# A change to a kernel

A Trainium2 kernel in raw Bass. Each change is traced through the code before it is run; then its result is given, and at the end why.

## The inputs

From the reference program:

~~~python
D_MODEL = 1024
BATCH = 1
SEQ = 256
DEPTH = 2
N_MIXERS = 2
N_CONV_LAYERS = (DEPTH + 1) // 2
N_POOL_LAYERS = DEPTH // 2
CONV_WIDTH = 3
POOL_WINDOWS = (2, 4, 8, 16)
N_POOL_GROUPS = len(POOL_WINDOWS)
POOL_GROUP_W = D_MODEL // N_POOL_GROUPS
N_KEYS = 128
N_EXPERTS = N_KEYS * N_KEYS
PEER_HEADS = 8
PEER_TOPK = 16
D_QUERY = 256
D_HALF = D_QUERY // 2
TOK_CHUNK = 128
N_MOD = 6
EPS = 1e-6
kernel_name = "hybrid_shortconv_pool_peer_adaln"
_drawn_inputs = setup_inputs
def setup_inputs(seed: int = 0) -> dict:
    key = jax.random.key(seed)
    ks = jax.random.split(key, 20)
    D = D_MODEL
    nrm = lambda k, shape, s: jax.random.normal(k, shape, jnp.float32) * s
    inv = D ** -0.5
    return {
        "x": nrm(ks[0], (BATCH, SEQ, D), 1.0),
        "c": nrm(ks[1], (BATCH, D), 1.0),
        "norm1_g": 1.0 + nrm(ks[2], (DEPTH, D), 0.05),
        "norm2_g": 1.0 + nrm(ks[3], (DEPTH, D), 0.05),
        "w_mod": nrm(ks[4], (DEPTH, D, N_MOD * D), 0.5 * inv),
        "b_mod": nrm(ks[5], (DEPTH, N_MOD * D), 0.02),
        "conv_w_in": nrm(ks[6], (N_CONV_LAYERS, D, 3 * D), inv),
        "conv_w": nrm(ks[7], (N_CONV_LAYERS, CONV_WIDTH, D), CONV_WIDTH ** -0.5),
        "conv_w_out": nrm(ks[8], (N_CONV_LAYERS, D, D), inv),
        "pool_w_in": nrm(ks[9], (N_POOL_LAYERS, D, D), inv),
        "pool_w_grp": nrm(ks[10], (N_POOL_LAYERS, N_POOL_GROUPS, POOL_GROUP_W, POOL_GROUP_W), POOL_GROUP_W ** -0.5),
        "pool_scale": 1.0 + nrm(ks[11], (N_POOL_LAYERS, D), 0.1),
        "pool_w_out": nrm(ks[12], (N_POOL_LAYERS, D, D), inv),
        "peer_w_q": nrm(ks[13], (DEPTH, D, PEER_HEADS * D_QUERY), inv),
        "peer_k1": nrm(ks[14], (DEPTH, N_KEYS, D_HALF), D_HALF ** -0.5),
        "peer_k2": nrm(ks[15], (DEPTH, N_KEYS, D_HALF), D_HALF ** -0.5),
        "peer_u": nrm(ks[16], (DEPTH, N_EXPERTS, D), inv),
        "peer_v": nrm(ks[17], (DEPTH, N_EXPERTS, D), 0.5),
        "final_g": 1.0 + nrm(ks[18], (D,), 0.05),
    }
def setup_inputs(seed=0):
    import zlib
    import numpy as np
    out = dict(_drawn_inputs(seed))
    spreads = {}
    factors = {}
    for name, (base, spread) in spreads.items():
        noise = np.random.default_rng([zlib.crc32(name.encode()), seed]).standard_normal(out[name].shape)
        drawn = base * np.exp(spread * noise) if base else spread * noise
        out[name] = __import__('jax').numpy.asarray(drawn.astype(out[name].dtype))
    for name, factor in factors.items():
        out[name] = (out[name] * factor).astype(out[name].dtype)
    return out
~~~

## The kernel

This version passes the check below. Parts that the changes do not touch are left out, as marked.

~~~python
from contextlib import ExitStack
import concourse.bass as bass
from concourse import mybir
F32 = mybir.dt.float32
F32R = mybir.dt.float32r
BF16 = mybir.dt.bfloat16
U32 = mybir.dt.uint32
ALU = mybir.AluOpType
ACT = mybir.ActivationFunctionType
AX_X = mybir.AxisListType.X
P = 128
D = 1024
DC = D // P
T = 256
TC = T // P
LAYERS = 2
NEXT = 5
MODS = 6
HEADS = 8
KEYS = 128
TOPK = 16
HALF = KEYS // 2
EPS = 1e-6
RING = 4
AHEAD = 3
WINDOWS = (16, 8, 4, 2)
PAD = max(WINDOWS)
TAPS = 3
SETS = HALF // 2
SET = T // SETS
PAIRS = SET // 2
TURN = 76
FIRST_SET = 80
PARTS = 3
LOWEST = -3.0e38
C_C, C_N1, C_N2 = 0, 8, 24
C_BM = 40
C_CW = C_BM + LAYERS * MODS * DC
C_PS = C_CW + TAPS * DC
C_FG = C_PS + DC
C_IOTA = C_FG + DC
C_EYE = C_IOTA + P
C_CNT = C_EYE + P
SMALL = C_CNT + len(WINDOWS) * PAD
HEAD = [(1, 0, 1), (1, 1, 1), (1, 2, 2), (1, 4, 2), (1, 6, 2), (0, 0, 2), (0, 2, 2), (0, 4, 2), (0, 6, 1), (0, 7, 1)]
STREAM = [[("conv_in", 24), ("conv_out", 8), ("query", 16), ("up", KEYS), ("down", KEYS)],
          [("pool_in", 8), ("pool_group", 4), ("pool_out", 8), ("query", 16), ("up", KEYS), ("down", KEYS)]]
def places():
    at, n = {}, 0
    for layer, runs in enumerate(STREAM):
        for name, tiles in runs:
            at[layer, name] = n
            n += tiles
    return at, n
class Steps:
    def __init__(self, eng, sem):
        self.eng, self.sem, self.n = eng, sem, 0
    def did(self, ins):
        ins.then_inc(self.sem, 1)
        self.n += 1
        return self.n
    def need(self, value):
        self.eng.wait_ge(self.sem, value)
    def link(self, ins):
        self.need(self.did(ins))
def program(nc, small, x_in, k_t, w_mod, conv_in, conv_out, query, up, down, pool_in, pool_group, pool_out,
            x_spill, out):
    AT, TILES = places()
    tiles_of = {("conv_in", 0): conv_in, ("conv_out", 0): conv_out, ("pool_in", 1): pool_in,
                ("pool_group", 1): pool_group, ("pool_out", 1): pool_out}
    for layer in range(LAYERS):
        for name, src in (("query", query), ("up", up), ("down", down)):
            tiles_of[name, layer] = src[layer]
    with ExitStack() as ctx:
        def sb(name, shape, dt):
            return ctx.enter_context(nc.sbuf_tensor(name, shape, dt))
        def sem(name):
            return ctx.enter_context(nc.semaphore(name))
        A = sb("acts", [P, KEYS * T], F32)
        raw = sb("raw", [P, RING, D], F32)
        high = [sb(f"high{s}", [P, DC, P], F32R) for s in range(RING)]
        low = [sb(f"low{s}", [P, DC, P], F32R) for s in range(RING)]
        mov_h = sb("mov_h", [P, DC, T], F32R)
        mov_l = sb("mov_l", [P, DC, T], F32R)
        sm = sb("sm", [P, SMALL], F32)
        mod = sb("mod", [P, MODS * DC], F32)
# ... lines 87 to 98 left out
        gate_rest = hot2[:].rearrange("p a b c d -> p (a b c d)").bitcast(F32)[:, 0:T]
        iota = sm[:, C_IOTA:C_IOTA + KEYS].bitcast(BF16).rearrange("p (n two) -> p n two", two=2)
        eye = sm[:, C_EYE:C_EYE + P]
        def part(a, n):
            return A[:, a:a + n]
        X = part(0, DC * T).rearrange("p (c t) -> p c t", c=DC)
        mtile = part(2048, 2 * D).rearrange("p (s n) -> p s n", s=2)
        ntile = part(10240, NEXT * D).rearrange("p (s n) -> p s n", s=NEXT)
        macc = part(4096, MODS * D).rearrange("p (m n) -> p m n", m=MODS)
        keys = part(15360, 2 * P).rearrange("p (s n) -> p s n", s=2)
        B0 = HALF * T
        mhead = part(B0, 2 * DC * D).rearrange("p (m k n) -> p m k n", m=2, k=DC)
        xr = part(13312, DC * T).rearrange("p (c t) -> p c t", c=DC)
        SQ0 = 11264
        sq = part(SQ0, DC * T).rearrange("p (c t) -> p c t", c=DC)
        sd = part(10240, TC)
        rstd = part(10240 + TC, TC)
        total = part(10240 + 3 * T, T)
        diag = part(10240 + 2 * TC, T).rearrange("p (c t) -> p c t", c=TC)
        vp = part(B0, 2 * (T + 2)).rearrange("p (s t) -> p s t", s=2)
        cs = part(B0 + 1024, 2 * T).rearrange("p (s t) -> p s t", s=2)
        cv = part(B0 + 1536, 3 * T).rearrange("p (s t) -> p s t", s=3)
        Z = part(B0 + 2560, DC * T).rearrange("p (c t) -> p c t", c=DC)
        UP = part(B0 + 4864, DC * (PAD + T)).rearrange("p (c t) -> p c t", c=DC)
        W1 = part(B0 + 7168, 2 * (PAD + T)).rearrange("p (c t) -> p c t", c=2)
        W2 = part(B0 + 7936, 2 * (PAD + T)).rearrange("p (c t) -> p c t", c=2)
        WS = part(B0 + 8704, 2 * PAD).rearrange("p (c t) -> p c t", c=2)
        ROWS = TC * HEADS
        B1 = TURN * T
        Q = part(B1, 2 * HEADS * T).rearrange("p (n t) -> p n t", n=2 * HEADS)
        S = part(B1 + 4096, ROWS * 2 * KEYS)
        EQ = part(B1 + 8192, 2 * 2 * TOPK * TOPK)
        o = B1 + 9216
        SC = part(o, T)
        FL = part(o + 256, T).bitcast(U32)
        IDX = part(o + 512, 2 * T).bitcast(U32)
        AB = part(o + 1024, 4 * TOPK).bitcast(U32)
        EX = part(o + 1088, 2 * T)
        GT = part(o + 1600, T)
        SUM = part(o + 1856, ROWS)
        RS = part(o + 1872, ROWS)
        twice = hot2[:, 0, 0]
        v16 = part(o + 1888, 4 * TOPK).rearrange("p (r s n) -> p r s n", r=2, s=2)
        s3 = part(o + 1952, 4 * KEYS).rearrange("p (r s n) -> p r s n", r=2, s=2)
        cand = part(o + 2464, 2 * TOPK * TOPK).rearrange("p (r n) -> p r n", r=2)
        cand2 = part(o + 2976, 2 * TOPK * TOPK).rearrange("p (r n) -> p r n", r=2)
        def psum(name, n):
            return ctx.enter_context(nc.psum_tensor(name, [P, n, 512], F32))
        ps = psum("ps", 2)
        gp = psum("gp", 2)
        acc = psum("acc", 4)
        raw_full = [sem(f"raw_full{s}") for s in range(RING)]
        high_ready = sem("high_ready")
        low_ready = sem("low_ready")
        product = sem("product")
        evac_dve = sem("evac_dve")
        evac_act = sem("evac_act")
        small_in, x_in_s, keys_in = sem("small_in"), sem("x_in_s"), sem("keys_in")
        mhead_in = [sem(f"mhead_in{n}") for n in range(len(HEAD))]
        mtile_in = [sem(f"mtile_in{n}") for n in range(2)]
        shift2_in = [sem(f"shift2_in{n}") for n in range(2)]
        shift2_used = sem("shift2_used")
        mtile_used = sem("mtile_used")
        next_in = [sem(f"next_in{n}") for n in range(NEXT)]
        next_used = sem("next_used")
        macc_done = sem("macc_done")
        msum_done = sem("msum_done")
        mod_taken = sem("mod_taken")
        const_ready = sem("const_ready")
        cexp = sem("cexp")
        x_ready = sem("x_ready")
        warmed = sem("warmed")
        sq_done, stat_done, sd_done = sem("sq_done"), sem("stat_done"), sem("sd_done")
        xr_done, mh_done, ml_done = sem("xr_done"), sem("mh_done"), sem("ml_done")
        z_ready = sem("z_ready")
        score_done, score_out = sem("score_done"), sem("score_out")
        soft_in, soft_exp = sem("soft_in"), sem("soft_exp")
        pick_done, turned, turned_out = sem("pick_done"), sem("turned"), sem("turned_out")
        hot1_ready = sem("hot1_ready")
        scattered, weighted = sem("scattered"), sem("weighted")
        wh_ready, wl_ready = sem("wh_ready"), sem("wl_ready")
        spilled, reloaded = sem("spilled"), sem("reloaded")
        acc_done = sem("acc_done")
        step = sem("step")
        diag_done, spread_done = sem("diag_done"), sem("spread_done")
        total_done = sem("total_done")
        stored = sem("stored")
        def tile_row(s):
            return raw[:, s]
        def flat(t):
            return t[:].rearrange("p a b -> p (a b)")
        block = ctx.enter_context(nc.Block())
        @block.sync
        def _(sp):
            sp.sem_inc(mtile_used, 2)
            sp.sem_inc(next_used, NEXT)
            sp.dma_start(sm[:], small).then_inc(small_in, 16)
            def load(layer, name, j, s):
                n0 = AT[layer, name]
                static = isinstance(j, int)
                if not (static and n0 + j < RING):
                    sp.wait_ge(low_ready, j + (n0 - RING + 1))
                src = tiles_of[name, layer]
                src = src[j] if static else src[bass.ds(j, 1)].rearrange("a p n -> (a p) n")
                sp.dma_start(tile_row(s), src).then_inc(raw_full[s], 16)
            def load_mod(layer, m, k, t, slot):
                sp.wait_ge(mtile_used, t + 1)
                sp.dma_start(mtile[:, slot], w_mod[layer, k * P:(k + 1) * P, m * D:(m + 1) * D]
                             ).then_inc(mtile_in[slot], 16)
            for n, (m, k, ks) in enumerate(HEAD):
                if n == 2:
                    sp.dma_start(A[:, 0:DC * T], x_in).then_inc(x_in_s, 16)
                if n == len(HEAD) - 2:
                    load(0, "conv_in", 0, 0)
                sp.dma_start(mhead[:, m, k:k + ks],
                             w_mod[0, k * P:(k + ks) * P, m * D:(m + 1) * D].rearrange("(k p) n -> p k n", p=P)
                             ).then_inc(mhead_in[n], 16)
            mods = [(m, k) for k in range(DC) for m in (2, 4)]
            behind = [3 + 3 * (u // 2) + 2 * (u % 2) for u in range(2 * DC)]
            shift2 = {10: 0, 18: 1, 24: 2, 25: 3, 27: 4, 28: 5, 30: 6, 31: 7}
            for t in range(1, 32):
                if t < 24:
                    load(0, "conv_in", t, t % RING)
                elif t < 32:
                    load(0, "conv_out", t - 24, t % RING)
                for u in range(2 * DC):
# ... lines 225 to 233 left out
            def run(layer, name, tiles, first=0):
                with sp.Fori(0, tiles // RING) as i:
                    for s in range(RING):
                        load(layer, name, i * RING + (first + s), s)
            for layer in range(LAYERS):
# ... lines 239 to 242 left out
                with sp.Fori(0, 16 // RING) as i:
                    for s in range(RING):
                        load(layer, "query", i * RING + s, s)
                        if s % 2:
                            sp.wait_ge(mtile_used, i * 2 + ((2 + layer) * DC + s // 2 + 1))
                            w = w_mod[layer, :, 5 * D:6 * D].rearrange("(k p) n -> k p n", p=P)
                            sp.dma_start(mtile[:, s // 2], w[bass.ds(i * 2 + s // 2, 1)].rearrange("a p n -> (a p) n")
                                         ).then_inc(mtile_in[s // 2], 16)
                run(layer, "up", KEYS)
                run(layer, "down", HALF)
                for q in range(RING):
# ... lines 254 to 257 left out
                if layer == 1:
                    run(1, "down", HALF - RING, HALF + RING)
                else:
                    sp.dma_start(keys, k_t[1]).then_inc(keys_in, 16)
                    def next_mod(i, q):
                        sp.wait_ge(next_used, i * NEXT + (q + 1))
                        w = w_mod[1, :, q * D:(q + 1) * D].rearrange("(k p) n -> k p n", p=P)
                        sp.dma_start(ntile[:, q], w[bass.ds(i, 1)].rearrange("a p n -> (a p) n")
                                     ).then_inc(next_in[q], 16)
# ... lines 267 to 277 left out
            for n in range(4):
                sp.wait_ge(xr_done, 4 * DC + 2 * n + 2)
                sp.dma_start(out[:, 2 * n * T:(2 * n + 2) * T],
                             A[:, B0 + 2 * n * T:B0 + (2 * n + 2) * T]).then_inc(stored, 16)
            sp.wait_ge(stored, 4 * 16)
        @block.gpsimd
        def _(pool):
            nc.gpsimd.memset(ones[:], 1.0).then_inc(const_ready, 1)
            nc.gpsimd.memset(eps[:], EPS).then_inc(const_ready, 1)
            nc.gpsimd.memset(zeros[:], 0.0).then_inc(const_ready, 1)
            nc.gpsimd.memset(macc[:, 2:MODS].rearrange("p m n -> p (m n)"), 0.0).then_inc(const_ready, 1)
        @block.scalar
        def _(act):
            act.sem_inc(evac_act, 2)
            act.sem_inc(evac_dve, 2)
            def round_tile(n, s):
                act.wait_ge(product, n + 1)
                nc.scalar.activation(flat(high[s]), tile_row(s), ACT.Copy).then_inc(high_ready, 1)
            def arrived(k, s):
                act.wait_ge(raw_full[s], k * 16)
            def ahead(i, n0, s):
                t = s + AHEAD
                arrived(i + (n0 // RING + t // RING + 1), t % RING)
                round_tile(i * RING + (n0 + t), t % RING)
            def load_table(func):
                warm_count[0] += 1
                nc.scalar.activation(warm[:], eps[:], func).then_inc(warmed, 1)
                act.wait_ge(warmed, warm_count[0])
            warm_count = [0]
            def norm(k):
                if k % 2 == 0:
                    for c in range(DC):
                        if k == 0:
                            act.wait_ge(x_in_s, 16)
                        else:
                            act.wait_ge(x_ready, (k // 2 - 1) * DC + c + 1)
                        nc.scalar.activation(sq[:, c], X[:, c], ACT.Square).then_inc(sq_done, 1)
                else:
                    act.dma_start(x_spill, flat2(X)).then_inc(spilled, 16)
                act.wait_ge(stat_done, k + 1)
                nc.scalar.activation(sd, gp[:, 0, 0:TC], ACT.Sqrt, bias=eps[:, 0:1],
                                     scale=1.0 / D).then_inc(sd_done, 1)
                if k == 4:
                    return
                if k == 0:
                    for n in range(AHEAD):
                        arrived(1, n)
                        nc.scalar.activation(flat(high[n]), tile_row(n), ACT.Copy).then_inc(high_ready, 1)
                shift = mod[:, (3 * (k % 2)) * DC:(3 * (k % 2) + 1) * DC]
                act.wait_ge(mod_taken, (2, 4, 6, 7)[k])
                for c in range(DC):
                    act.wait_ge(xr_done, DC * k + c + 1)
                    nc.scalar.activation(mov_h[:, c], xr[:, c], ACT.Identity,
                                         bias=shift[:, c:c + 1]).then_inc(mh_done, 1)
            def flat2(v):
                return v.rearrange("p c t -> p (c t)")
            def split_z(n_products, ready):
                act.wait_ge(product, n_products + RING)
                for c in range(DC):
                    act.wait_ge(*ready(c))
                    nc.scalar.activation(mov_h[:, c], Z[:, c], ACT.Copy).then_inc(mh_done, 1)
            def only_round(n0, tiles):
                with act.Fori(0, tiles // RING) as i:
                    for s in range(RING):
                        ahead(i, n0, s)
            def round_and_square(n0, evac0):
                with act.Fori(0, DC // RING) as i:
                    for s in range(RING):
                        ahead(i, n0, s)
                        act.wait_ge(evac_dve, i * RING + (2 + evac0 + s + 1))
                        nc.scalar.activation(A[:, bass.ds(i * (RING * T) + (SQ0 + s * T), T)],
                                             A[:, bass.ds(i * (RING * T) + s * T, T)], ACT.Square
                                             ).then_inc(sq_done, 1)
# ... lines 351 to 355 left out
            for layer in range(LAYERS):
                norm_k = 2 * layer
                norm(norm_k)
                if layer == 0:
                    only_round(AT[0, "conv_in"], 24)
                    split_z(AT[0, "conv_out"], lambda c: (evac_dve, 2 + 3 * (c + 1)))
                    round_and_square(AT[0, "conv_out"], 24)
                else:
                    only_round(AT[1, "pool_in"], 8)
                    split_z(AT[1, "pool_group"], lambda c: (z_ready, c + 1))
# ... lines 366 to 371 left out
                with act.Fori(0, 16 // RING) as i:
                    for s in range(RING):
                        ahead(i, n0, s)
                        act.wait_ge(product, i * RING + (n0 + s + 1 + RING))
                        nc.scalar.activation(A[:, bass.ds(i * (RING * T) + (B1 + s * T), T)],
                                             ps[:, s % 2, 0:T], ACT.Copy).then_inc(evac_act, 1)
                act.wait_ge(spilled, 16 * (layer + 1))
                n0 = AT[layer, "up"]
                def gelu(i, first, s):
                    ahead(i, n0 + first, s)
                    act.wait_ge(product, i * RING + (n0 + first + s + 1 + RING))
                    nc.scalar.activation(A[:, bass.ds(i * (RING * T) + (first + s) * T, T)],
                                         ps[:, s % 2, 0:T], ACT.Gelu).then_inc(evac_act, 1)
                def gelus(first, trips):
                    with act.Fori(0, trips) as i:
                        for s in range(RING):
                            gelu(i, first, s)
                for n in range(8):
                    gelu(0, n - n % RING, n % RING)
                    act.wait_ge(score_done, 8 * layer + n + 1)
                    nc.scalar.activation(S[:, n * 512:(n + 1) * 512], gp[:, n % 2, :], ACT.Copy
                                         ).then_inc(score_out, 1)
                gelus(8, (TURN - RING - 8) // RING)
# ... lines 395 to 399 left out
                    gelu(0, TURN - RING, s)
                act.wait_ge(turned, layer + 1)
                gelus(TURN, (KEYS - TURN) // RING)
                n0 = AT[layer, "down"]
                def weight(g, s):
                    nc.scalar.activation(mov_h[:, s], A[:, bass.ds(g * T, T)] if not isinstance(g, int)
                                         else A[:, g * T:(g + 1) * T], ACT.Copy).then_inc(wh_ready, 1)
                for half in range(2):
                    first = half * HALF
                    act.wait_ge(weighted, (2 * layer + half + 1) * SETS)
                    for s in range(AHEAD):
                        act.wait_ge(product, n0 + first + s + 1 + (RING - 1 - s if half == 0 else 0))
                        weight(first + s, s)
                    with act.Fori(0, HALF // RING - 1) as i:
                        for s in range(RING):
                            ahead(i, n0 + first, s)
                            weight(i * RING + (first + s + AHEAD), (s + AHEAD) % RING)
                    last = n0 + first + HALF - RING
                    if half == 1:
                        load_table(ACT.Sqrt)
                    for s in range(RING):
                        if last + s + AHEAD < TILES:
                            ahead(0, last, s)
                        if s + AHEAD < RING:
                            if last + s + AHEAD >= TILES:
                                act.wait_ge(product, last + s + AHEAD + 1)
                            weight(first + HALF - RING + s + AHEAD, (s + AHEAD) % RING)
            norm(4)
        @block.vector
        def _(dve):
            steps = Steps(dve, step)
            did, need, link = steps.did, steps.need, steps.link
            def turn(v, n):
                return v.rearrange("p (r n) -> p r n", n=n)
            def rest_of(n):
                if n < TILES:
                    dve.wait_ge(high_ready, n + 1)
                    nc.vector.tensor_tensor(flat(low[n % RING]), tile_row(n % RING),
                                            flat(high[n % RING]).bitcast(F32), ALU.subtract).then_inc(low_ready, 1)
            def slot(n):
                rest_of(n + AHEAD)
            dve.wait_ge(cexp, 1)
            link(nc.vector.tensor_scalar(ctmp[:], ctmp[:], 1.0, None, ALU.add))
            link(nc.vector.reciprocal(ctmp[:], ctmp[:]))
            link(nc.vector.tensor_tensor(cact[:], ctmp[:], sm[:, C_C:C_C + DC], ALU.mult))
            link(nc.vector.tensor_copy(twice, sm[:, C_IOTA:C_IOTA + KEYS].unsqueeze(2).broadcast_to([P, KEYS, 2])))
            link(nc.vector.tensor_copy(iota, twice))
            def add_mod(m, tile, k, first):
                c = cact[:, k:k + 1]
                if first:
                    return nc.vector.tensor_scalar(macc[:, m], tile, c, None, ALU.mult)
                return nc.vector.scalar_tensor_tensor(macc[:, m], tile, c, macc[:, m], ALU.mult, ALU.add)
            def head_mod(m):
                for n, (block_, k0, ks) in enumerate(HEAD):
                    if block_ == m:
                        dve.wait_ge(mhead_in[n], 16)
                        for k in range(k0, k0 + ks):
                            link(add_mod(m, mhead[:, m, k], k, k == 0))
                dve.sem_inc(macc_done, 1)
            sums = [0]
            def finish_mod(layer, ms):
                sums[0] += 1
                dve.wait_ge(msum_done, sums[0])
                for m in ms:
                    a, b = m * DC, (m + 1) * DC
                    bm = C_BM + layer * MODS * DC
                    ins = nc.vector.tensor_tensor(mod[:, a:b], gp[:, 1, a:b], sm[:, bm + a:bm + b], ALU.add)
                ins.then_inc(mod_taken, 1)
                dve.wait_ge(mod_taken, sums[0])
            def norm(k, shift_last=None):
                g0 = (C_N1, C_N2)[k % 2] + (k // 2) * DC
                if k == 0:
                    head_mod(1)
                dve.wait_ge(sd_done, k + 1)
                link(nc.vector.reciprocal(rstd, sd))
                for tc in range(TC):
                    nc.vector.tensor_scalar(diag[:, tc], eye, rstd[:, tc:tc + 1], None, ALU.mult
                                            ).then_inc(diag_done, 1)
                if k == 0:
                    head_mod(0)
                    finish_mod(0, (1,))
                if k < 4:
                    scale = mod[:, (3 * (k % 2) + 1) * DC:(3 * (k % 2) + 2) * DC]
                    link(nc.vector.scalar_tensor_tensor(gs[:], scale, 1.0, sm[:, g0:g0 + DC], ALU.add, ALU.mult))
                    weight = gs[:]
                else:
                    weight = sm[:, C_FG:C_FG + DC]
                if k == 0:
                    rest_of(0)
                dve.wait_ge(spread_done, k + 1)
                if k < 4:
                    shift = mod[:, (3 * (k % 2)) * DC:(3 * (k % 2) + 1) * DC]
                def scaled(c):
                    dst = xr[:, c] if k < 4 else A[:, B0 + c * T:B0 + (c + 1) * T]
                    nc.vector.scalar_tensor_tensor(dst, X[:, c], weight[:, c:c + 1], gp[:, 0, T:2 * T], ALU.mult,
                                                   ALU.mult).then_inc(xr_done, 1)
                def rest(c):
                    moved[0] += 1
                    dve.wait_ge(mh_done, moved[0])
                    nc.vector.scalar_tensor_tensor(mov_l[:, c], xr[:, c], shift[:, c:c + 1],
                                                   mov_h[:, c].bitcast(F32), ALU.add,
                                                   ALU.subtract).then_inc(ml_done, 1)
                lag = 4 if shift_last else 2
                for c in range(DC):
                    if shift_last and c == lag:
                        shift_last()
                    scaled(c)
                    if k < 4 and c >= lag:
                        rest(c - lag)
                if k < 4:
                    for c in range(DC - lag, DC):
                        rest(c)
                if k == 0:
                    for n in range(1, AHEAD):
                        rest_of(n)
            moved = [0]
            def split_z():
                for c in range(DC):
                    moved[0] += 1
                    dve.wait_ge(mh_done, moved[0])
                    nc.vector.tensor_tensor(mov_l[:, c], Z[:, c], mov_h[:, c].bitcast(F32),
                                            ALU.subtract).then_inc(ml_done, 1)
            def bank(n0, j):
                slot(n0 + j)
                dve.wait_ge(product, n0 + j + 1 + RING)
                return ps[:, j % 2, 0:T]
            def use_mtile(m, k, t, slot_):
                dve.wait_ge(mtile_in[slot_], t)
                add_mod(m, mtile[:, slot_], k, False).then_inc(mtile_used, 1)
            def residual(n0, layer):
                t0 = layer * (DC - 1)
                def add_squares(c):
                    if c >= 2:
                        dve.wait_ge(total_done, t0 + c - 1)
                    dve.wait_ge(sq_done, (2 * layer + 1) * DC + c + 1)
                    nc.vector.tensor_tensor(total, sq[:, 0] if c == 1 else total, sq[:, c],
                                            ALU.add).then_inc(total_done, 1)
                for c in range(DC):
# ... lines 538 to 543 left out
                    if c >= 2:
                        add_squares(c - 1)
                    dve.wait_ge(product, n0 + c + 1 + RING)
                    nc.vector.scalar_tensor_tensor(X[:, c], ps[:, c % 2, 0:T], mod[:, 2 * DC + c:2 * DC + c + 1],
                                                   X[:, c], ALU.mult, ALU.add).then_inc(evac_dve, 1)
# ... lines 549 to 551 left out
                def beside():
                    slot(n0 + tile[0])
                    tile[0] += 1
                def four(p):
                    return [(r, side, S[:, (2 * p + r) * 2 * KEYS + side * KEYS:][:, 0:KEYS])
                            for r in range(2) for side in range(2)]
                def index(p, r, side):
                    a = ((2 * p + r) * 2 + side) * TOPK
                    return IDX[:, a:a + TOPK]
                def best(p, r):
                    a = (2 * p + r) * TOPK
                    return SC[:, a:a + TOPK], FL[:, a:a + TOPK]
# ... lines 564 to 675 left out
                def over(v, n):
                    v = v[:, k * SET:(k + 1) * SET].rearrange("p (h two) -> p h two", two=2)
                    return v.unsqueeze(2).broadcast_to([P, PAIRS, n, 2])
                def number(a, b):
                    return iota[:, a:b].unsqueeze(1).broadcast_to([P, PAIRS, b - a, 2])
# ... lines 681 to 688 left out
            def weigh(layer, half, k):
                u = k % 2
                dve.wait_ge(scattered, (2 * layer + half) * SETS + k + 1)
                a = A[:, half * B0:half * B0 + HALF * T].rearrange("p (g t) -> p g t", t=T)
                a = a[:, :, k * SET:(k + 1) * SET]
                g = gp[:, u, :].rearrange("p (t g) -> p g t", t=SET)
                nc.vector.tensor_tensor(a, a, g, ALU.mult).then_inc(weighted, 1)
            for layer in range(LAYERS):
                if layer == 0:
# ... lines 698 to 701 left out
                    for j in range(DC):
# ... lines 703 to 712 left out
                        link(nc.vector.scalar_tensor_tensor(cv[:, 1], vp[:, q, 1:1 + T], w[1], cv[:, 0],
                                                            ALU.mult, ALU.add))
                        three = did(nc.vector.scalar_tensor_tensor(cv[:, 2], vp[:, q, 2:2 + T], w[2], cv[:, 1],
                                                                   ALU.mult, ALU.add))
                        p = bank(n0, 3 * j + 2)
                        need(three)
                        nc.vector.tensor_tensor(Z[:, j], p, cv[:, 2], ALU.mult).then_inc(evac_dve, 1)
                        use_mtile(4, j, (j + 1) * 16, 1)
# ... lines 721 to 725 left out
                    norm(1)
                else:
                    dve.wait_ge(x_ready, DC)
                    finish_mod(1, (0, 1))
                    norm(2)
                    n0 = AT[1, "pool_in"]
                    link(nc.vector.memset(UP[:, :, 0:PAD], 0.0))
                    for g, w in enumerate(WINDOWS):
                        for j in (2 * g, 2 * g + 1):
                            p = bank(n0, j)
# ... lines 736 to 756 left out
                    for j in range(4):
                        p = bank(n0, j)
                        for c in range(2):
                            ins = nc.vector.tensor_scalar(Z[:, 2 * j + c], ps[:, j % 2, c * T:(c + 1) * T],
                                                          sm[:, C_PS + 2 * j + c:C_PS + 2 * j + c + 1], None, ALU.mult)
                        ins.then_inc(evac_dve, 1)
# ... lines 763 to 778 left out
                for j in range(TURN + 2, FIRST_SET):
                    slot(n0 + j)
                dve.wait_ge(evac_act, 2 + layer * (16 + KEYS) + 16 + HALF)
                k = 0
                for j in range(FIRST_SET, KEYS):
                    slot(n0 + j)
                    if (j - FIRST_SET) % 3:
# ... lines 786 to 790 left out
                def low_weight(g):
                    if g < KEYS:
                        s = g % RING
                        dve.wait_ge(wh_ready, g + (layer * KEYS + 1))
                        nc.vector.tensor_tensor(mov_l[:, s], A[:, g * T:(g + 1) * T], mov_h[:, s].bitcast(F32),
                                                ALU.subtract).then_inc(wl_ready, 1)
                for g in range(AHEAD):
                    low_weight(g)
                hots(1, 0)
                hots(1, 1)
                dve.wait_ge(evac_act, 2 + (layer + 1) * (16 + KEYS))
                for j in range(HALF):
                    slot(n0 + j)
                    if j + AHEAD < HALF:
                        low_weight(j + AHEAD)
                    if j % 2:
                        weigh(layer, 1, j // 2)
                        if j // 2 + 2 < SETS:
                            hots(1, j // 2 + 2)
                for g in range(AHEAD):
                    low_weight(HALF + g)
                for j in range(HALF):
                    slot(n0 + HALF + j)
                    low_weight(HALF + j + AHEAD)
                    i, q = j // 8, j % 8
                    if layer == 0 and q < NEXT:
                        dve.wait_ge(next_in[q], i * 16 + 16)
                        if i:
                            dve.wait_ge(next_used, i * NEXT + (q + 1))
                        add_mod(q, ntile[:, q], i, i == 0).then_inc(next_used, 1)
                dve.wait_ge(reloaded, 16 * (layer + 1))
                for c in range(DC):
                    if c % 2 == 0 and c < DC - 2:
                        dve.wait_ge(acc_done, 3 * layer + c // 2 + 1)
                    elif c % 2 == 0:
                        dve.wait_ge(product, n0 + KEYS + RING)
                    nc.vector.scalar_tensor_tensor(X[:, c], acc[:, c // 2, (c % 2) * T:(c % 2 + 1) * T],
                                                   mod[:, 5 * DC + c:5 * DC + c + 1], X[:, c],
                                                   ALU.mult, ALU.add).then_inc(x_ready, 1)
            norm(4)
        @block.tensor
        def _(pe):
            pe.sem_inc(product, RING)
            pe.wait_ge(const_ready, 3)
            sums = [0]
            def sum_mod(ms):
                if sums[0]:
                    pe.wait_ge(mod_taken, sums[0])
                sums[0] += 1
                for m in ms:
                    for c in range(DC):
                        ins = nc.tensor.matmul(gp[:, 1, m * DC + c:m * DC + c + 1], macc[:, m, c * P:(c + 1) * P],
                                               ones[:, 0:1], start=True, stop=True)
                ins.then_inc(msum_done, 1)
            def token_sums(k, parts):
                for n, (sem_, value, src) in enumerate(parts):
                    pe.wait_ge(sem_, value)
                    for tc in range(TC):
                        ins = nc.tensor.matmul(gp[:, 0, tc:tc + 1], src[:, tc * P:(tc + 1) * P], ones[:, 0:1],
                                               start=(n == 0 and tc == 0), stop=(n == len(parts) - 1),
                                               skip_group_check=True)
                ins.then_inc(stat_done, 1)
            def square_sums(k):
                if k % 2:
                    token_sums(k, [(total_done, (k // 2 + 1) * (DC - 1), total)])
                else:
                    token_sums(k, [(sq_done, DC * k + c + 1, sq[:, c]) for c in range(DC)])
            def spread(k):
                for tc in range(TC):
                    pe.wait_ge(diag_done, TC * k + tc + 1)
                    ins = nc.tensor.matmul(gp[:, 0, T + tc * P:T + (tc + 1) * P], ones[:], diag[:, tc],
                                           start=True, stop=True)
                ins.then_inc(spread_done, 1)
            moved = [0]
            def moving(c):
                pe.wait_ge(ml_done, moved[0] * DC + c + 1)
            def three(dst, s, c, mv, first, last, skip=False):
                for n, (w, m) in enumerate(((high, mov_h), (high, mov_l), (low, mov_h))):
                    ins = nc.tensor.matmul(dst, w[s][:, c], m[:, mv], start=(first and n == 0),
                                           stop=(last and n == 2), skip_group_check=skip)
                return ins
            def project(layer, name, i, s, evac, evac0):
                pe.wait_ge(low_ready, i * RING + (AT[layer, name] + s + 1))
                pe.wait_ge(evac, i * RING + (evac0 + s + 1))
                for c in range(DC):
                    if s == 0:
                        moving(c)
                    ins = three(ps[:, s % 2, 0:T], s, c, c, c == 0, c == DC - 1)
                ins.then_inc(product, 1)
            def run(layer, name, tiles, evac, evac0):
                with pe.Fori(0, tiles // RING) as i:
                    for s in range(RING):
                        project(layer, name, i, s, evac, evac0)
                if name != "query":
                    moved[0] += 1
            for layer in range(LAYERS):
                out_act = layer * (16 + KEYS)
                if layer == 1:
                    pe.wait_ge(weighted, 2 * SETS)
# ... lines 890 to 897 left out
                if layer == 0:
# ... lines 899 to 904 left out
                    square_sums(1)
                else:
                    pe.wait_ge(evac_act, 2 + out_act)
                    run(1, "pool_in", 8, evac_dve, 32)
                    sum_mod((2, 3))
                    for s in range(RING):
                        pe.wait_ge(low_ready, AT[1, "pool_group"] + s + 1)
                        pe.wait_ge(evac_dve, 40 + s + 1)
                        for oc in range(2):
                            for kc in range(2):
                                pe.wait_ge(ml_done, moved[0] * DC + 2 * s + kc + 1)
                                ins = three(ps[:, s % 2, oc * T:(oc + 1) * T], s, 2 * oc + kc, 2 * s + kc,
                                            kc == 0, kc == 1)
                        ins.then_inc(product, 1)
                    moved[0] += 1
                    sum_mod((4,))
# ... lines 921 to 925 left out
                def up_tile(i, first, s, per=RING):
                    pe.wait_ge(low_ready, i * per + (n0 + first + s + 1))
                    pe.wait_ge(evac_act, i * per + (out_act + 16 + first + s + 1))
                    for c in range(DC):
                        ins = three(ps[:, s % 2, 0:T], s % RING, c, c, c == 0, c == DC - 1)
                    ins.then_inc(product, 1)
                def scores(n):
                    if n == 0:
                        pe.wait_ge(evac_act, 2 + out_act + 16)
                        pe.wait_ge(keys_in, 16 * (layer + 1))
                    elif n == 1:
                        pe.wait_ge(mod_taken, sums[0])
                    else:
                        pe.wait_ge(score_out, 8 * layer + n - 1)
                    for q in range(4):
                        tc, hs = n // 4, 4 * (n % 4) + q
                        ins = nc.tensor.matmul(gp[:, n % 2, q * P:(q + 1) * P], Q[:, hs, tc * P:(tc + 1) * P],
                                               keys[:, hs % 2], start=True, stop=True)
                    ins.then_inc(score_done, 1)
                def scatter(half, i, k, per=0):
                    k0 = (2 * layer + half) * SETS
                    u = k % 2
                    pe.wait_ge(hot1_ready, i * per + (k0 + k + 1))
                    for j in range(SET):
                        for n in range(PARTS):
                            ins = nc.tensor.matmul(gp[:, u, j * HALF:(j + 1) * HALF], hot2[:, u, j // 2, :, j % 2],
                                                   hot1[:, u, n, j // 2, :, j % 2], start=(n == 0),
                                                   stop=(n == PARTS - 1))
                    ins.then_inc(scattered, 1)
# ... lines 955 to 965 left out
                pe.wait_ge(pick_done, layer + 1)
                pe.wait_ge(score_out, 8 * (layer + 1))
                for dst, src in ((gp[:, 0, 0:T], EX[:, 0:T]), (gp[:, 0, T:2 * T], EX[:, T:2 * T]),
                                 (gp[:, 1, 0:T], GT)):
                    for tc in range(TC):
                        ins = nc.tensor.matmul(dst[:, tc * P:(tc + 1) * P], src[:, tc * P:(tc + 1) * P], eye,
                                               start=True, stop=True)
                ins.then_inc(turned, 1)
                moved[0] += 1
                for s in range(2, RING):
                    up_tile(0, TURN, s)
                with pe.Fori(0, (KEYS - FIRST_SET) // 12) as i:
                    for s in range(12):
                        up_tile(i, FIRST_SET, s, 12)
                        if s % 3 < 2:
                            scatter(0, i, s // 3 * 2 + s % 3, 8)
                if layer == 1:
                    pe.wait_ge(x_ready, DC)
                for b in range(4):
                    for q in range(4):
                        nc.tensor.matmul(acc[:, b, q * P:(q + 1) * P], zeros[:], zeros[:], start=(q == 0),
                                         stop=False, skip_group_check=True)
                n0 = AT[layer, "down"]
                for half in range(2):
                    def down_tile(i, s, closing):
                        pe.wait_ge(low_ready, i * RING + (n0 + half * HALF + s + 1))
                        pe.wait_ge(wl_ready, i * RING + (layer * KEYS + half * HALF + s + 1))
                        for c in range(DC):
                            ins = three(acc[:, c // 2, (c % 2) * T:(c % 2 + 1) * T], s, c, s, False, closing, True)
                            if closing and c % 2 and c < DC - 1:
                                ins.then_inc(acc_done, 1)
                        ins.then_inc(product, 1)
                    if half == 0:
                        with pe.Fori(0, HALF // RING) as i:
                            for s in range(RING):
                                down_tile(i, s, False)
                                if s % 2 == 0:
                                    scatter(1, i, s // 2, 2)
                    else:
                        with pe.Fori(0, HALF // RING - 1) as i:
                            for s in range(RING):
                                down_tile(i, s, False)
                        for s in range(RING):
                            if layer == 0 and s == RING - 1:
                                pe.wait_ge(next_used, NEXT + NEXT * DC)
                                pe.wait_ge(weighted, 2 * SETS)
                                sum_mod((0, 1))
                            down_tile(HALF // RING - 1, s, s == RING - 1)
            square_sums(4)
            spread(4)
def kernel(**inputs):
    import numpy as np
    import concourse.bacc as bacc
    from concourse.bass_utils import run_bass_kernel_spmd
    a = {k: np.asarray(v) for k, v in inputs.items()}
    def chunks(v):
        v = v.reshape(-1, DC, P)
        return v.transpose(2, 0, 1).reshape(P, -1)
    def tiles(w):
        k, n = w.shape
        return w.reshape(k // P, P, n // P, P).transpose(2, 1, 0, 3).reshape(n // P, P, k)
    groups = len(WINDOWS)
    pool_in = tiles(a["pool_w_in"][0]).reshape(groups, -1, P, D)[::-1].reshape(DC, P, D)
    pool_scale = a["pool_scale"].reshape(groups, -1)[::-1].reshape(1, D)
    pool_out = a["pool_w_out"][0].reshape(groups, -1, D)[::-1].reshape(D, D)
    counts = np.array([[1.0 / min(t + 1, w) for t in range(PAD)] for w in WINDOWS], np.float32).reshape(1, -1)
    small = np.concatenate([
        chunks(a["c"]), chunks(a["norm1_g"]), chunks(a["norm2_g"]), chunks(a["b_mod"]), chunks(a["conv_w"]),
        chunks(pool_scale), chunks(a["final_g"]),
        np.broadcast_to(np.arange(P, dtype=np.float32), (P, P)), np.eye(P, dtype=np.float32),
        np.broadcast_to(counts, (P, counts.size))], axis=1)
    order = [g * DC + j for j in range(DC) for g in (1, 2, 0)]
    grp = a["pool_w_grp"][0][::-1].reshape(4, 2, P, 2, P).transpose(0, 2, 3, 1, 4).reshape(4, P, 4 * P)
    arrays = {
        "small": small,
        "x_t": a["x"][0].T.reshape(DC, P, T).transpose(1, 0, 2).reshape(P, DC * T),
        "k_t": np.stack([a["peer_k1"].transpose(0, 2, 1), a["peer_k2"].transpose(0, 2, 1)], axis=2),
        "w_mod": a["w_mod"],
        "conv_in": tiles(a["conv_w_in"][0])[order],
        "conv_out": tiles(a["conv_w_out"][0]),
        "query": np.stack([tiles(w) for w in a["peer_w_q"]]),
        "up": a["peer_u"].reshape(LAYERS, KEYS, P, DC, P).transpose(0, 1, 4, 3, 2).reshape(LAYERS, KEYS, P, D),
        "down": a["peer_v"].reshape(LAYERS, KEYS, P, D),
        "pool_in": pool_in,
        "pool_group": np.concatenate([grp, np.zeros_like(grp)], axis=2),
        "pool_out": tiles(pool_out),
    }
    nc = bacc.Bacc("TRN2", target_bir_lowering=False, num_devices=1)
    args = []
    for name, v in arrays.items():
        arrays[name] = v = np.ascontiguousarray(v)
        args.append(nc.dram_tensor(name, v.shape, mybir.dt.from_np(v.dtype), kind="ExternalInput").ap())
    x_spill = nc.dram_tensor("x_spill", (P, DC * T), F32, kind="Internal").ap()
    out = nc.dram_tensor("out", (P, DC * T), F32, kind="ExternalOutput").ap()
    program(nc, *args, x_spill, out)
    r = run_bass_kernel_spmd(nc, [arrays], core_ids=[0])
    got = np.asarray(r.results[0]["out"])
    return got.reshape(P, DC, T).transpose(2, 1, 0).reshape(1, T, D)
~~~

## The check

Each version is built for the chip and then run in the instruction-level simulator with its race detector on. The run must end, and the outputs must be finite and agree with the reference within bounds. A version can fail by a data race, a semaphore race, a deadlock, NaN or inf, wrong values, a read of memory that it has not written, or a refusal by the build. The simulator fills memory that was never written with NaN and refuses most reads of bytes that still belong to an earlier tile.

## Change 1, to the kernel above

~~~diff
--- before.py
+++ after.py
@@ -124,6 +124,7 @@
         W2 = part(B0 + 7936, 2 * (PAD + T)).rearrange("p (c t) -> p c t", c=2)
         WS = part(B0 + 8704, 2 * PAD).rearrange("p (c t) -> p c t", c=2)
         ROWS = TC * HEADS
+        E = part(B0, TC * D).rearrange("p (tc n) -> p tc n", tc=TC)
         B1 = TURN * T
         Q = part(B1, 2 * HEADS * T).rearrange("p (n t) -> p n t", n=2 * HEADS)
         S = part(B1 + 4096, ROWS * 2 * KEYS)
@@ -179,6 +180,9 @@
         wh_ready, wl_ready = sem("wh_ready"), sem("wl_ready")
         spilled, reloaded = sem("spilled"), sem("reloaded")
         acc_done = sem("acc_done")
+        acc_out_act = sem("acc_out_act")
+        acc_out_dve = sem("acc_out_dve")
+        back = sem("back")
         step = sem("step")
         diag_done, spread_done = sem("diag_done"), sem("spread_done")
         total_done = sem("total_done")
@@ -187,6 +191,9 @@
             return raw[:, s]
         def flat(t):
             return t[:].rearrange("p a b -> p (a b)")
+        def turned_back(c):
+            b = (ps, acc)[c // 4]
+            return b[:, c % 4 // 2, (c % 2) * T:(c % 2 + 1) * T]
         block = ctx.enter_context(nc.Block())
         @block.sync
         def _(sp):
@@ -424,6 +431,10 @@
                             if last + s + AHEAD >= TILES:
                                 act.wait_ge(product, last + s + AHEAD + 1)
                             weight(first + HALF - RING + s + AHEAD, (s + AHEAD) % RING)
+                for b in (0, 2):
+                    act.wait_ge(acc_done, 3 * layer + b + 1)
+                    nc.scalar.activation(E[:, b % 2, (b // 2) * 512:(b // 2 + 1) * 512], acc[:, b, :], ACT.Copy
+                                         ).then_inc(acc_out_act, 1)
             norm(4)
         @block.vector
         def _(dve):
@@ -818,13 +829,18 @@
                         if i:
                             dve.wait_ge(next_used, i * NEXT + (q + 1))
                         add_mod(q, ntile[:, q], i, i == 0).then_inc(next_used, 1)
+                for b in (1, 3):
+                    if b == 1:
+                        dve.wait_ge(acc_done, 3 * layer + 2)
+                    else:
+                        dve.wait_ge(product, n0 + KEYS + RING)
+                    nc.vector.tensor_copy(E[:, b % 2, (b // 2) * 512:(b // 2 + 1) * 512], acc[:, b, :]
+                                          ).then_inc(acc_out_dve, 1)
                 dve.wait_ge(reloaded, 16 * (layer + 1))
                 for c in range(DC):
-                    if c % 2 == 0 and c < DC - 2:
-                        dve.wait_ge(acc_done, 3 * layer + c // 2 + 1)
-                    elif c % 2 == 0:
-                        dve.wait_ge(product, n0 + KEYS + RING)
-                    nc.vector.scalar_tensor_tensor(X[:, c], acc[:, c // 2, (c % 2) * T:(c % 2 + 1) * T],
+                    if c % 2 == 0:
+                        dve.wait_ge(back, (layer * DC + c) // 2 + 1)
+                    nc.vector.scalar_tensor_tensor(X[:, c], turned_back(c),
                                                    mod[:, 5 * DC + c:5 * DC + c + 1], X[:, c],
                                                    ALU.mult, ALU.add).then_inc(x_ready, 1)
             norm(4)
@@ -990,9 +1006,13 @@
                     def down_tile(i, s, closing):
                         pe.wait_ge(low_ready, i * RING + (n0 + half * HALF + s + 1))
                         pe.wait_ge(wl_ready, i * RING + (layer * KEYS + half * HALF + s + 1))
-                        for c in range(DC):
-                            ins = three(acc[:, c // 2, (c % 2) * T:(c % 2 + 1) * T], s, c, s, False, closing, True)
-                            if closing and c % 2 and c < DC - 1:
+                        for b in range(4):
+                            tok = slice(b % 2 * P, (b % 2 + 1) * P)
+                            cols = slice(b // 2 * 512, (b // 2 + 1) * 512)
+                            for n, (v, w) in enumerate(((high, mov_h), (low, mov_h), (high, mov_l))):
+                                ins = nc.tensor.matmul(acc[:, b, :], w[:, s, tok], flat(v[s])[:, cols], start=False,
+                                                       stop=(closing and n == 2), skip_group_check=True)
+                            if closing and b < 3:
                                 ins.then_inc(acc_done, 1)
                         ins.then_inc(product, 1)
                     if half == 0:
@@ -1011,6 +1031,15 @@
                                 pe.wait_ge(weighted, 2 * SETS)
                                 sum_mod((0, 1))
                             down_tile(HALF // RING - 1, s, s == RING - 1)
+                for c in range(DC):
+                    if c % 4 == 0:
+                        pe.wait_ge(acc_out_act, 2 * layer + c // 4 + 1)
+                        pe.wait_ge(acc_out_dve, 2 * layer + c // 4 + 1)
+                    for tc in range(TC):
+                        ins = nc.tensor.matmul(turned_back(c)[:, tc * P:(tc + 1) * P], E[:, tc, c * P:(c + 1) * P],
+                                               eye, start=True, stop=True)
+                    if c % 2:
+                        ins.then_inc(back, 1)
             square_sums(4)
             spread(4)
 def kernel(**inputs):
~~~

### Trace

1. The diff, hunk by hunk.
 - `E = part(B0, TC * D)`: an F32 view of `acts`, columns 16384 to 18432, indexed [tc, n].
 - Three semaphores: `acc_out_act`, `acc_out_dve`, `back`.
 - `turned_back(c)`: chunks 0 to 3 in `ps` banks 0 and 1, chunks 4 to 7 in `acc` banks 0 and 1.
 - ACT: after each layer's down tiles, copies `acc` banks 0 and 2 to `E`.
 - DVE: copies `acc` banks 1 and 3 to `E`. The residual add now reads `turned_back(c)` behind `back`; the `acc_done` and product waits move to the copies.
 - PE `down_tile`: operand roles swap, so each bank b holds 128 tokens by 512 model columns.
 - PE: sixteen matmuls against `eye` follow the closing tile.

2. Does the swapped product compute the same sums? A matmul gives lhsT.T @ rhs. The stationary operand `w[:, s, tok]` is [128 experts, 128 tokens], and the moving operand `flat(v[s])[:, cols]` is [128 experts, 512]. For b=0, tokens 0:128 and columns 0:512; b=1, tokens 128:256 and columns 0:512; b=3, tokens 128:256 and columns 512:1024. The pairs are high·mov_h, low·mov_h, high·mov_l, the same three products as `three`. Each output is 512 fp32, one 2 KiB bank, and both operands are F32R tensors in SBUF. Shapes and values hold.

3. Do the accumulation bits survive the new footprint? Before the down phase four zero matmuls per bank run with `start=(q == 0)`, covering columns 0 to 511 on all 128 partitions. The Trainium skill's PSUM page says the first-matmul flag clears the bits over the bank and a later write without it adds where the bit is set. Every bank is therefore zero with bits set, and all `start=False` products add. No other group opens in these banks during the phase: `scatter` and `sum_mod` use `gp`.

4. Completion counts. In the closing tile `if closing and b < 3` adds three to `acc_done` per layer: banks 0, 1, 2 give 1, 2, 3 in layer 0 and 4, 5, 6 in layer 1. ACT waits `3 * layer + b + 1`: 1 and 3, then 4 and 6. DVE waits `3 * layer + 2`: 2, then 5. Bank 3 waits `n0 + KEYS + RING` on `product`, which starts at RING, so it means all 128 down tiles. Each increment sits on the bank's last matmul, and the PSUM page says matmuls complete in program order. ACT reading bank 0 while PE writes bank 1 is no collision, nor are ACT on 2 and DVE on 3.

5. Are the bytes under `E` free? Columns 16384 to 18432 are weights g=64 to 71. ACT reads them in `weight`, DVE in `low_weight`; `weigh` rewrites them before that. PE waits `wl_ready` up to `layer * KEYS + 128` before the closing tile, and DVE raises each step only after `wh_ready`. `acc_done` is thus after every reader and writer on both engines. The neighbours `ntile` (10240 to 15360), `keys` (15360 to 15616), `X` (0 to 2048) and `xr` do not overlap. `mhead`, `vp`, `cs` and `cv` do, but belong to the earlier layer 0 stages. That suspicion closes on the `wl_ready` wait.

6. Who writes `E` before PE reads it? For c=0 PE waits `acc_out_act` and `acc_out_dve` at `2 * layer + 1`: bank 0 filled E[:,0,0:512], bank 1 filled E[:,1,0:512]. Chunks 0 to 3 read columns 0 to 511. For c=4 both waits are `2 * layer + 2`, when banks 2 and 3 filled columns 512 to 1023. Layer 1 waits 3 and 4. All 2048 columns are written before use. The copies are 4-byte PSUM reads to SBUF on ACT and DVE, both legal.

7. The return transposes. `E[:, tc, c*P:(c+1)*P]` is [tokens, d]; with `eye` the result is [d, tokens], placed at `tc * P` of the chunk's 256 columns. All operands are F32. Each is `start=True` and none accumulates, so clearing bits in a half-filled bank loses no data. Chunk c=7 lands in acc[:,1,256:512].

8. Are the destination banks free? `ps` was last read by Gelu 127 on ACT. DVE waits the full `evac_act` before second-half work, and PE later waits `wl_ready` values raised after that. For c=4, acc bank 0 was copied by ACT's first step and bank 1 by DVE's first, both already required at c=0. No reader remains.

9. Could DVE read a bank under PE? `back` rises at odd c, after both chunks of a bank. DVE waits `(layer * DC + c) // 2 + 1`: 1 to 4, then 5 to 8. At c=0 ps bank 0 is complete while PE proceeds to ps bank 1. The bank pairs never meet. `back` has one incrementing engine.

10. What orders the next reuse? Layer 1's `pool_in` writes `ps`: `project` calls `moving(c)`, waiting `ml_done` from DVE `norm(2)`, after `dve.wait_ge(x_ready, DC)`. So layer 0's eight residual reads are finished. The zero matmuls in layer 1 wait `x_ready` at DC as well. `E` in layer 1 is next written by Gelu of g=64 and above, far behind the same product chain. In `norm(4)` DVE writes A from B0, the same columns as `E`; DVE has waited `back` 8 by then, so PE's reads are done.

11. Can the new waits make a circle? ACT finishes its `ahead` steps for the next tiles before waiting `acc_done`; the last needs product of down tile 126 only. DVE's last `slot` needs that rounding, not the copies. In layer 0 the closing tile waits `next_used` 45 and `weighted`, raised earlier on DVE. PE then waits for the copies, which need only PE's finished banks. DVE's `reloaded` wait comes after both its copies and does not hold PE. The SP lines that raise `reloaded` are left out; the diff does not touch them.

12. ACT table state: in each layer `load_table(ACT.Sqrt)` precedes the copies. The skill's ScalarE page says copy is in every set, so no wrong table results.

13. Weighing up: no fault was found in shapes, counts, banks or bytes. The riskiest new access is writing `E` over weights 64 to 71, closed by PE's `wl_ready` wait before the closing tile; next is `ps` reuse, closed by `ml_done` after `x_ready`. The forecast is a run that ends with agreeing values.

Verdict before the run: it passes the check (chance of passing: 88 in 100).

### Result

The version passed the check. It also gave the right result on a Trainium2 chip.

## Why change 1 passed

A near version failed with a data race:

~~~text
PsumBankConflict: PSUM bank conflict (core 0): DVE READ(ps) and the earlier PE WRITE(ps) both use PSUM bank 0, partitions 0-31, and nothing orders them: the earlier instruction is PE instruction #7440 and engine DVE is only synchronized with PE instructions through #7438.
Prior Instruction I-8711 :  PE Matmult out=[dt.float32@ps_set+384:[[1024, 128], [1, 128]]] in=[dt.float32@sm_set+304:[[496, 128], [1, 128]], dt.float32@acts_set+17536:[[32768, 128], [1, 128]]] start_tensor_calc=True stop_tensor_calc=True tile_size=(128, 128) tile_position=(0, 0)  update:S[back]++1
[cut]
~~~

From that version to this one:

~~~diff
--- before.py
+++ after.py
@@ -839,5 +839,6 @@
                 dve.wait_ge(reloaded, 16 * (layer + 1))
                 for c in range(DC):
-                    dve.wait_ge(back, layer * DC + c + 1)
+                    if c % 2 == 0:
+                        dve.wait_ge(back, (layer * DC + c) // 2 + 1)
                     nc.vector.scalar_tensor_tensor(X[:, c], turned_back(c),
                                                    mod[:, 5 * DC + c:5 * DC + c + 1], X[:, c],
@@ -1038,5 +1039,6 @@
                         ins = nc.tensor.matmul(turned_back(c)[:, tc * P:(tc + 1) * P], E[:, tc, c * P:(c + 1) * P],
                                                eye, start=True, stop=True)
-                    ins.then_inc(back, 1)
+                    if c % 2:
+                        ins.then_inc(back, 1)
             square_sums(4)
             spread(4)
~~~

The easiest place to break is the handover of transposed chunks from PE to DVE. `turned_back(c)` puts two chunks in each PSUM bank: chunks 0 and 1 share `ps` bank 0, and chunks 6 and 7 share `acc` bank 1. The PSUM skill page gives the rule: two engines may not touch one bank and quadrant at once, even at disjoint columns.

Here `if c % 2:` lets `back` rise only on the odd chunk's last matmul, and DVE waits `(layer * DC + c) // 2 + 1` at even c: 1 to 4 in layer 0, 5 to 8 in layer 1. PE has then left the bank DVE reads.

The near version raised `back` for every chunk and waited `layer * DC + c + 1`. Its message names a PE write at `ps_set+384` from `acts_set+17536`. That is `E[:, 1, 128:256]` (16384 + 1024 + 128), chunk 1's second half, in bank 0. DVE was ordered only through #7438, while the write was #7440, so the read is likely chunk 0's residual add. Its columns were finished; its bank was not.

The other handovers also hold. `E` covers weights 64 to 71, and `wl_ready` puts their readers before the closing tile. The `acc_out_act` and `acc_out_dve` waits precede every read of `E` and the reuse of `acc` banks 0 and 1.

The trace in hindsight. The forecast was right. Step 9 decided it: `back` rises at odd c, after both chunks of a bank, with waits 1 to 4 and then 5 to 8, and the near version's message confirms that this pairing is needed. The recounts agree: `acc_done` 1 to 3 and 4 to 6, weights 64 to 71, `next_used` 45, and a last rounding that needs the product of down tile 126. Step 13 ranked the write of `E` over old weights as riskiest, though the bank sharing closed in step 9 was the place that broke in the near version. Step 11 left the raising of `reloaded` to omitted SP lines; the run that ended settles that doubt for the simulator, and the correct chip run agrees.

To carry over. When a change packs two results into one PSUM bank, another engine drains them and nothing orders the later write behind the read, check that the completion count rises after the last write to the whole bank, not after the columns being read.
